# A change to a kernel

A Trainium2 kernel in raw Bass. Each change is traced through the code before it is run; then its result is given, and at the end why.

## The inputs

From the reference program:

~~~python
D_MODEL = 1024
BATCH = 1
SEQ = 256
DEPTH = 2
D_MIX = D_MODEL
HEAD_DIM = 64
N_Q_HEADS = 8
N_KV_HEADS = 2
GQA_GROUP = N_Q_HEADS // N_KV_HEADS
D_ATTN = N_Q_HEADS * HEAD_DIM
D_KV = N_KV_HEADS * HEAD_DIM
WINDOW = 128
ATT_BLOCK = 128
N_BUCKETS = 32
MAX_DISTANCE = 128
D_CONV = D_MIX // 4
CONV_WIDTH = 3
D_SGU = D_MIX // 4
SGU_GROUPS = 4
SGU_GROUP_DIM = D_SGU // SGU_GROUPS
SGU_CHUNK = 128
IN_SPLITS = (D_ATTN, D_KV, D_KV, D_CONV, D_CONV, D_CONV, D_SGU, D_SGU)
D_IN = D_ATTN + 2 * D_KV + 3 * D_CONV + 2 * D_SGU
PEER_HEADS = 8
PEER_TOPK = 16
N_KEYS = 128
N_EXPERTS = N_KEYS * N_KEYS
PEER_QDIM = 256
PEER_HALF = PEER_QDIM // 2
PEER_TOKEN_BLOCK = 128
EPS = 1e-6
NEG_INF = -1e30
CHUNK = 64
N_MIXERS = 2
N_GLA_LAYERS = (DEPTH + 1) // 2
N_LRU_LAYERS = DEPTH // 2
GLA_HEADS = 4
GLA_DK = D_MODEL // 2 // GLA_HEADS
GLA_DV = D_MODEL // GLA_HEADS
GLA_QK = GLA_HEADS * GLA_DK
GLA_VD = GLA_HEADS * GLA_DV
GLA_GATE_RANK = 16
GLA_GATE_TAU = 16.0
LRU_WIDTH = D_MODEL
def setup_inputs(seed=0):
    out = dict(first_inputs(seed))
    for name, value in second_inputs(seed + 1).items():
        if name != "x":
            out[name + "_2"] = value
    return out
def setup_inputs(seed=0):
    import zlib
    import numpy as np
    out = dict(_drawn_inputs(seed))
    spreads = {}
    factors = {'norm2_g': 3.172,
     'q_norm_g': 4.447,
     'k_norm_g': 3.824,
     'attn_sink': 12.035,
     'sgu_b': 13.806,
     'lru_b_r_2': 30.224,
     'lru_b_i_2': 8.0,
     'gla_b_gate_2': 3.655,
     'gla_norm_g_2': 3.745}
    for name, (base, spread) in spreads.items():
        noise = np.random.default_rng([zlib.crc32(name.encode()), seed]).standard_normal(out[name].shape)
        drawn = base * np.exp(spread * noise) if base else spread * noise
        out[name] = __import__('jax').numpy.asarray(drawn.astype(out[name].dtype))
    for name, factor in factors.items():
        out[name] = (out[name] * factor).astype(out[name].dtype)
    return out
~~~

## The kernel

This version passes the check below. Parts that the changes do not touch are left out, as marked.

~~~python
from contextlib import ExitStack
import numpy as np
import concourse.bass as bass
from concourse import mybir
P = 128
D = 1024
KT = D // P
T = 256
TB = T // P
DEPTH = 2
LAYERS = 2 * DEPTH
EPS = 1e-6
# ... lines 13 to 25 left out
CONV2 = 4
SLOT = 16 * P
RING = 2
TURN = 4
BANKS = 4
ADA_RING = 2
QUARTERS = 4
QT_TILES = NKEYS // QUARTERS
QT_SLOTS = QT_TILES // 2
LATE = QT_SLOTS // 2
GROUP = 512 // QT_TILES
EXP_SLOTS = 6
def plan():
    slot, unit, s, u = {}, {}, 0, 0
    def stage(name, slots, units):
        nonlocal s, u
        slot[name], unit[name] = s, u
        s += slots
        u += units
    for l in range(LAYERS):
        stage(("norm", 2 * l), 0, 1)
        stage(("mod", l), 0, 1)
        if l < DEPTH:
            stage(("q", l), 2, 2)
            stage(("kv", l), 1, 1)
# ... lines 51 to 56 stand in the diff
            stage(("PT", l), 0, 6)
            stage(("PV", l), 0, 2)
            stage(("sguT", l), 0, 1)
            stage(("attnT", l), 0, 2)
            if l == 0:
                stage(("mod_rest", l), 0, 1)
# ... lines 63 to 102 left out
SLOT_OF, UNIT_OF = plan()
COLS = {}
def _cols():
    n = 0
    for name, w in (
# ... lines 108 to 111 left out
        + [("lcw", 32), ("lcb", 8), ("lbr", 8), ("lbi", 8), ("lam", 8), ("rw", 128), ("rb", 16)]
# ... lines 113 to 118 left out
ROOM = 24576
ACT0, ACT1, TOP = 0, 8192, 16384
MT, SQ, H = ACT1, ACT1 + 2048, ACT1 + 6144
# ... lines 122 to 127 stand in the diff
          rc=23552, tmp=23808)
FIRST_CONST = 2560
GLA_CONST = 512 + 256 + 512 + 128
L2 = dict(bg=0, ng=512, wgu=768, wa=1280, qT=1408, k=2432, v=3456, gs=5504, alr=7552,
          lg=12288, e=13312, kd=14336, S=16384, o=18432, osq=20480, gam=22528, zz=22560)
L3 = dict(gate=0, xp=2048, xc=4120, r=18432, i=12288, a=14336, t=16384, m=18432, b=12288, hs=20480)
MOE = dict(cb=8192, he=0, si=2048, cT=12288)
def program(nc, x, w, ada, small, first_const, gla_const, out):
    with ExitStack() as ctx:
        def sb(name, shape, dt=F32):
            return ctx.enter_context(nc.sbuf_tensor(name, shape, dt))
        def sem(name):
            return ctx.enter_context(nc.semaphore(name))
        ring = sb("ring", [P, RING, SLOT])
        ada_ring = sb("ada_ring", [P, ADA_RING, D])
        xT = sb("xT", [P, KT, T])
        w_hi, w_lo = sb("w_hi", [P, RING, SLOT], F32R), sb("w_lo", [P, RING, SLOT], F32R)
        h_hi, h_lo = sb("h_hi", [P, KT, T], F32R), sb("h_lo", [P, KT, T], F32R)
        a_hi, a_lo = sb("a_hi", [P, 2, 512], F32R), sb("a_lo", [P, 2, 512], F32R)
        arena = sb("arena", [P, ROOM])
# ... lines 148 to 173 left out
        unit = [ctx.enter_context(nc.psum_tensor(f"unit{i}", [P, 512], F32)) for i in range(BANKS)]
        acc = [ctx.enter_context(nc.psum_tensor(f"acc{i}", [P, 512], F32)) for i in range(4)]
        slot_landed = [sem(f"slot_landed{i}") for i in range(RING)]
# ... lines 177 to 182 stand in the diff
        half_read = sem("half_read")
        hi_made, acc_read, a_hi_made, a_made = (
            sem("hi_made"), sem("acc_read"), sem("a_hi_made"), sem("a_made"))
        h_hi_made, h_made, he_made = sem("h_hi_made"), sem("h_made"), sem("he_made")
        unit_full = [sem(f"unit_full{i}") for i in range(BANKS)]
        unit_taken = [sem(f"unit_taken{i}") for i in range(BANKS)]
        dve_step, act_step, pool_step = sem("dve_step"), sem("act_step"), sem("pool_step")
        x_landed, cols_landed, const_landed = sem("x_landed"), sem("cols_landed"), sem("const_landed")
        consts_made = sem("consts_made")
        c_ready = sem("c_ready")
        x_ready, sq_ready, std_ready, h_ready = (
            sem("x_ready"), sem("sq_ready"), sem("std_ready"), sem("h_ready"))
        acc_full, o_full = sem("acc_full"), sem("o_full")
        bias_masked = sem("bias_masked")
        qk_var, qk_std, qk_ready = sem("qk_var"), sem("qk_std"), sem("qk_ready")
        yc_ready, yc_sq, yc_std = sem("yc_ready"), sem("yc_sq"), sem("yc_std")
        vn_var, vn_std, vn_ready = sem("vn_var"), sem("vn_std"), sem("vn_ready")
        lg_ready, exp_done = sem("lg_ready"), sem("exp_done")
        ys_var, ys_std, ys_ready = sem("ys_var"), sem("ys_std"), sem("ys_ready")
        ya_var, ya_std, ya_ready = sem("ya_var"), sem("ya_std"), sem("ya_ready")
        m_ready = sem("m_ready")
        best_ready, gate_exp, pick_ready = sem("best_ready"), sem("gate_exp"), sem("pick_ready")
        hot_ready = sem("hot_ready")
        z_ready, soft_done, la_ready, kd_ready = (
            sem("z_ready"), sem("soft_done"), sem("la_ready"), sem("kd_ready"))
        o_var, o_std, o_ready = sem("o_var"), sem("o_std"), sem("o_ready")
        xc_ready, lam_abs, lam_exp, lam_ready = sem("xc_ready"), sem("lam_abs"), sem("lam_exp"), sem("lam_ready")
        tanh_done, m_sq, m_root = sem("tanh_done"), sem("m_sq"), sem("m_root")
        comb_ready = sem("comb_ready")
        stored = sem("stored")
        def room(at, *shape):
            n = int(np.prod(shape))
            v = arena[:, at:at + n]
            if len(shape) == 2:
                v = v.rearrange("p (a b) -> p a b", b=shape[1])
            elif len(shape) == 3:
                v = v.rearrange("p (a b c) -> p a b c", b=shape[1], c=shape[2])
            return v
        def spread(a, axis, shape):
            return a.unsqueeze(axis).broadcast_to(shape)
        def col(name, i=None):
            at, n = COLS[name]
            return cols[:, at:at + n] if i is None else cols[:, at + i:at + i + 1]
        mT = room(MT, KT, T)
# ... lines 227 to 233 stand in the diff
        class Steps:
            def __init__(self, eng, s):
                self.eng, self.sem, self.n, self.base = eng, s, 0, 0
            def __call__(self, ins):
                self.n += 1
                ins.then_inc(self.sem, 1)
            def sync(self, back=0):
                self.eng.wait_ge(self.sem, self.base + (self.n - back))
            def enter(self, it, per):
                self.base, self.per, self.at = it * per, per, self.n
            def leave(self, times):
                assert self.n - self.at == self.per, self.n - self.at
                self.base = 0
                self.n = self.at + self.per * times
        def upto(base, it, step):
            return base if it is None else it * step + base
        def wait_full(eng, u, it=None, per=0):
            eng.wait_ge(unit_full[u % BANKS], upto(u // BANKS + 1, it, per // BANKS))
        def wait_taken(eng, u, it=None, per=0):
            eng.wait_ge(unit_taken[u % BANKS], upto(u // BANKS + 1, it, per // BANKS))
        def bank(u):
            return unit[u % BANKS]
        def wait_slot(eng, n, it=None, turn=TURN):
            eng.wait_ge(slot_landed[n % RING], upto(16 * (n // RING + 1), it, 16 * turn // RING))
# ... lines 258 to 266 left out
        def hi_part(act, n, half, it=None, turn=TURN):
            wait_slot(act, n, it, turn)
            i, c = half_of(n, half)
            nc.scalar.activation(w_hi[:, i, c], ring[:, i, c], ACT.Copy).then_inc(hi_made, 1)
        def lo_part(eng, ns, n, half, it=None, turn=TURN):
            eng.wait_ge(hi_made, upto(2 * split_index(n) + half + 1, it, 2 * turn))
            i, c = half_of(n, half)
            ns.tensor_tensor(w_lo[:, i, c], ring[:, i, c], w_hi[:, i, c].bitcast(F32),
                             ALU.subtract).then_inc((slot_read if half else half_made)[i], 1)
        def a_rest(eng, ns, count, it, step, a, src):
            eng.wait_ge(a_hi_made, upto(count, it, step))
            ns.tensor_tensor(a_lo[:, a, :], src, a_hi[:, a, :].bitcast(F32), ALU.subtract).then_inc(a_made, 1)
        def wait_half_read(eng, n, it=None, turn=TURN):
            eng.wait_ge(half_read, upto(split_index(n) + 1, it, turn))
# ... lines 281 to 294 left out
        def _(sp):
            sp.dma_start(cols[:, :], small).then_inc(cols_landed, 16)
            sp.dma_start(xT[:, :, :], x.rearrange("(k p) t -> p k t", p=P)).then_inc(x_landed, 16)
            first = ada[0].rearrange("(n a) p d -> n p a d", a=2)
            for i, at in enumerate(ADA_AT):
# ... lines 300 to 305 stand in the diff
            with sp.Fori(1, SLOT_OF["end"] // TURN) as it:
                for s in range(TURN):
                    sp.wait_ge(slot_read[s % RING], it * (TURN // RING) + s // RING)
                    sp.dma_start(ring[:, s % RING, :], w[it * TURN + s]).then_inc(slot_landed[s % RING], 16)
            sp.wait_ge(h_ready, 2 * LAYERS + 1)
            sp.dma_start(out.rearrange("(k p) t -> p k t", p=P), hT[:, :, :]).then_inc(stored, 16)
            sp.wait_ge(stored, 16)
        @block.gpsimd
        def _(pool):
            g = nc.gpsimd
            steps = Steps(pool, pool_step)
            flat = ada.rearrange("l a p d -> (l a) p d")
            def ada_load(piece, s):
# ... lines 319 to 325 stand in the diff
                steps(g.tensor_tensor(p3, p3, spread(c, 2, [P, KT, P]), ALU.mult))
                for n in (512, 256):
                    steps.sync()
                    steps(g.tensor_tensor(piece[:, 0:n], piece[:, 0:n], piece[:, n:2 * n], ALU.add))
                steps.sync()
                at = (turn * ADA_RING + s) * P
                at = slice(at, at + P) if it is None else bass.ds(it * (ADA_RING * P) + at, P)
                g.tensor_tensor((ada_sum if l else ada_rest)[:, at], piece[:, 0:P],
# ... lines 334 to 346 stand in the diff
                        ada_piece(l, turns - 1, s, None, False)
            def ada_and_rests(l):
                turns = QT_SLOTS // TURN
                assert len(stages[2:]) * turns * ADA_RING == 48
                for i, (kind, q, _) in enumerate(stages[2:]):
                    up = kind == "up"
                    act_q = arena[:, (q % 2) * 8192:(q % 2 + 1) * 8192]
                    base = QT_SLOTS * (QUARTERS * l + q)
                    def turn(it, first, last):
                        for s in range(first, first + TURN):
                            if up and not (last and s >= QT_SLOTS - 2):
                                src = act_q[:, (s + 2) * 512:(s + 3) * 512] if it is None else (
                                    act_q[:, bass.ds(it * (TURN * 512) + (s + 2) * 512, 512)])
                                a_rest(pool, g, base + s + 3, it, TURN, s % 2, src)
                            if s % 2:
                                ada_piece(l + 1, i * turns + first // TURN, s % TURN // 2, it)
                    if up:
                        for s in range(2):
                            a_rest(pool, g, base + s + 1, None, 0, s, act_q[:, s * 512:(s + 1) * 512])
                    with pool.Fori(0, turns - up) as it:
                        steps.enter(it, ADA_RING * 3)
                        turn(it, 0, False)
                    steps.leave(turns - up)
                    if up:
                        turn(None, QT_SLOTS - TURN, True)
# ... lines 372 to 383 left out
            steps(g.memset(ones[:, :], 1.0 / D))
            steps(g.memset(one[:, :], 1.0))
            steps(g.iota(iota[:, :], pattern=[[1, TOPK]], base=0, channel_multiplier=0,
                         allow_small_or_imprecise_dtypes=True))
            steps(g.iota(steps_of[:, :, :], pattern=[[1, P], [0, GROUP]], base=0, channel_multiplier=0,
                         allow_small_or_imprecise_dtypes=True))
            steps.sync()
            steps(g.affine_select(out=ident[:, :], in_=ident[:, :], compare_op=ALU.not_equal,
                                  fill=1.0, base=0, pattern=[[-1, P]], channel_multiplier=1))
            steps(g.affine_select(out=later[:, :], in_=later[:, :], compare_op=ALU.is_gt,
                                  fill=0.0, base=0, pattern=[[-1, P]], channel_multiplier=1))
            steps(g.affine_select(out=chunk_of[:, 0:1], in_=chunk_of[:, 0:1], compare_op=ALU.is_ge,
                                  fill=0.0, base=CHUNK - 1, pattern=[[0, 1]], channel_multiplier=-1))
            steps(g.affine_select(out=chunk_of[:, 1:2], in_=chunk_of[:, 1:2], compare_op=ALU.is_ge,
                                  fill=0.0, base=-CHUNK, pattern=[[0, 1]], channel_multiplier=1))
# ... lines 399 to 402 left out
            def first_masks(l):
                pool.wait_ge(const_landed, 16 * (l + 1))
                b = room(L1["bias"], HEADS, T)
                steps(g.affine_select(out=b, in_=b, compare_op=ALU.is_ge, fill=NEG, base=P,
                                      pattern=[[0, HEADS], [-1, T]], channel_multiplier=1))
                steps.sync()
                steps(g.affine_select(out=b, in_=b, compare_op=ALU.is_gt, fill=NEG, base=0,
                                      pattern=[[0, HEADS], [1, T]], channel_multiplier=-1))
                steps.sync()
                wv = room(L1["sgw"], 4, P)
                g.affine_select(out=wv, in_=wv, compare_op=ALU.is_ge, fill=0.0, base=0,
# ... lines 414 to 420 stand in the diff
                if l:
                    pool.wait_ge(x_ready, 2 * l)
                if 0 < l < DEPTH:
                    pool.dma_start(arena[:, 0:FIRST_CONST], first_const[l]).then_inc(const_landed, 16)
                    first_masks(l)
# ... lines 426 to 432 stand in the diff
                    ada_and_rests(l)
                elif l + 1 < LAYERS:
                    pool.wait_ge(x_ready, 2 * l + 1)
                    ada_loop(l + 1, 48 // ADA_RING)
        @block.tensor
        def _(pe):
# ... lines 439 to 442 left out
            def slot_mms(n, mms, ends=(), after=True):
                wait_slot(pe, n)
                ends = dict(ends)
                for i, (o, a, b, start, stop) in enumerate(mms):
# ... lines 447 to 467 left out
            def products(o, n, i, hi, lo, start, stop):
                a, b = w_hi[:, n % RING, i * P:(i + 1) * P], w_lo[:, n % RING, i * P:(i + 1) * P]
# ... lines 470 to 472 left out
            def wait_parts(n, half, it=None, turn=TURN):
                if half:
                    pe.wait_ge(slot_read[n % RING], upto(n // RING + 1, it, turn // RING))
                else:
                    pe.wait_ge(half_made[n % RING], upto(split_index(n) // RING + 1, it, turn // RING))
            def split_unit(n, u, it, per, turn=TURN, between=None):
                open_bank(u, it, per)
                for j in range(2):
                    wait_parts(n, j, it, turn)
# ... lines 482 to 489 left out
            def split_sum(n, a, it, turn=TURN):
                for j in range(2):
                    wait_parts(n, j, it, turn)
# ... lines 493 to 496 left out
            def transposes(u, srcs):
                open_bank(u)
                for i, a in enumerate(srcs):
# ... lines 500 to 510 left out
            def mod_sums(u, sums, first, n):
                open_bank(u)
                for i in range(n):
                    ins = mm(bank(u)[:, first + i:first + i + 1], sums[:, i * P:(i + 1) * P], one[:, :],
                             start=True, stop=True)
# ... lines 516 to 530 stand in the diff
            def clear_acc(n=None):
                for b in range(4):
                    ins = mm(acc[b][:, :], zeros[:, 0:P], zeros[:, :], start=True, stop=False,
# ... lines 534 to 536 left out
            def first_mixer(l):
# ... lines 538 to 547 left out
                qk = room(L1["qk"], TB, 640)
                pe.wait_ge(qk_ready, l + 1)
                u = UNIT_OF["qkT", l]
# ... lines 551 to 556 stand in the diff
                for b in range(TB):
                    wait_taken(pe, UNIT_OF["qkT", l] + 1 + b)
                    nk = P * (b + 1)
# ... lines 560 to 612 left out
            def gates(l, gq, g, it, groups, per):
                u = gate_unit(l, gq, g)
                open_bank(u, it, per)
                pe.wait_ge(hot_ready, upto((T // GROUP) * (QUARTERS * l + gq) + g + 1, it, groups))
# ... lines 617 to 754 left out
            def lru(l):
# ... lines 756 to 759 left out
                xc = room(L3["xc"], KT, T)
# ... lines 761 to 773 left out
            def moe(l):
                pe.wait_ge(h_ready, 2 * l + 2)
                u = UNIT_OF["router", l]
                at, _ = COLS["rw"]
# ... lines 778 to 804 left out
                turn = 2 * EXP_SLOTS
# ... lines 806 to 825 left out
        def _(act):
# ... lines 827 to 890 left out
            def stage(l, kind, q):
                n = SLOT_OF[kind, l, q]
                act_q = arena[:, (q % 2) * 8192:(q % 2 + 1) * 8192]
                end = n + QT_SLOTS == SLOT_OF["up", l, 3] + QT_SLOTS
                def slot(s, it, last):
                    ahead = not (end and last and s >= QT_SLOTS - 2)
                    if ahead:
                        wait_half_read(act, n + s, it)
                        hi_part(act, n + s + 2, 0, it)
                    if kind == "down":
                        u, per = down_unit(l, q, s), down_units(q, s)
                        wait_full(act, u, it, per)
                    else:
                        act.wait_ge(acc_read, upto(QT_SLOTS * (QUARTERS * l + q) + s + 1, it, TURN))
                    if ahead:
                        hi_part(act, n + s + 2, 1, it)
                    if kind == "up" and not (last and s >= QT_SLOTS - 2):
                        at = (s + 2) * 512 if it is None else bass.ds(it * (TURN * 512) + (s + 2) * 512, 512)
                        a_part(s % 2, act_q[:, at:at + 512] if it is None else act_q[:, at])
                    if kind == "down":
                        take(u, act_q[:, bass.ds(it * (TURN * 512) + s * 512, 512)], bank(u)[:, :], ACT.Gelu,
                             it, per)
                if kind == "down":
                    for first in (0, LATE):
                        with act.Fori(0, LATE // TURN) as it:
                            steps.enter(it, 1)
                            load_function(ACT.Gelu)
                            for s in range(first, first + TURN):
                                slot(s, it, False)
                        steps.leave(LATE // TURN)
                        if q == 0:
                            b = first // LATE
                            act.wait_ge(best_ready, 2 * l + b + 1)
                            af(pick[:, 2, b, :], pick[:, 2, b, :], ACT.Exp).then_inc(gate_exp, 1)
                else:
                    wait_taken(act, gate_unit(l, q, T // GROUP - 1))
                    for s in range(2):
                        a_part(s, act_q[:, s * 512:(s + 1) * 512])
                    with act.Fori(0, QT_SLOTS // TURN - 1) as it:
                        for s in range(TURN):
                            slot(s, it, False)
                    for s in range(QT_SLOTS - TURN, QT_SLOTS):
                        slot(s, None, True)
# ... lines 934 to 979 left out
            def lru(l):
# ... lines 981 to 987 left out
                xp = room(L3["xp"], KT, T + CONV2 - 1)
# ... lines 989 to 991 left out
                for name, o, bias in (("lru_r", "r", "lbr"), ("lru_i", "i", "lbi")):
                    ov = room(L3[o], KT, T)
                    for blk in range(4):
                        u = UNIT_OF[name, l] + blk
                        wait_full(act, u)
                        steps(af(ov[:, 2 * blk, :], bank(u)[:, 0:T], ACT.Sigmoid, bias=col(bias, 2 * blk)))
                        take(u, ov[:, 2 * blk + 1, :], bank(u)[:, T:2 * T], ACT.Sigmoid, bias=col(bias, 2 * blk + 1))
# ... lines 999 to 1010 left out
                act.wait_ge(m_sq, 1)
                af(room(L3["m"], 2048), room(L3["m"], 2048), ACT.Sqrt).then_inc(m_root, 1)
            def moe(l):
# ... lines 1014 to 1030 left out
                turn = 2 * EXP_SLOTS
                def experts(it, last):
                    for e in range(2):
                        m = n + EXP_SLOTS * e
                        for s in range(4):
                            us = u + 4 * e + s
                            wait_half_read(act, m + s, it, turn)
                            hi_part(act, m + s + 2, 0, it, turn)
                            wait_full(act, us, it, 8)
                            hi_part(act, m + s + 2, 1, it, turn)
# ... lines 1041 to 1046 left out
                        for s in range(2):
                            if not (last and e == 1):
                                wait_half_read(act, m + 4 + s, it, turn)
                                hi_part(act, m + EXP_SLOTS + s, 0, it, turn)
                                act.wait_ge(acc_read, it * 4 + (hidden_base(l) + 2 * e + s + 1))
                                hi_part(act, m + EXP_SLOTS + s, 1, it, turn)
# ... lines 1053 to 1068 left out
        def _(dve):
            v = nc.vector
            steps = Steps(dve, dve_step)
# ... lines 1072 to 1086 stand in the diff
                                steps.sync(1 if k < KT - 1 else 1 - i % 2)
                                ins = stt(o, a, c[:, k:k + 1], o, ALU.mult, ALU.add)
                            if k < KT - 1:
# ... lines 1090 to 1095 stand in the diff
            def take_mods(u, l, first, end):
                wait_full(dve, u)
                at, _ = COLS["b_ada", l]
                took(tt(mod[:, first:end], bank(u)[:, first:end], cols[:, at + first:at + end], ALU.add), u)
                wait_taken(dve, u)
            def mods(l):
                if l:
                    dve.wait_ge(x_ready, 2 * l)
                take_mods(UNIT_OF["mod", l], l, 0, 48 if l else FIRST)
# ... lines 1105 to 1107 left out
            def norm(i):
                u = UNIT_OF["norm", i]
                wait_full(dve, u)
                took(ts(rstd[:, :], bank(u)[:, 0:T], EPS, None, ALU.add), u)
                dve.wait_ge(std_ready, i + 1)
                steps(v.reciprocal(rstd[:, :], rstd[:, :]))
# ... lines 1114 to 1118 left out
                for k in range(KT):
                    if i < 2 * LAYERS:
                        sh = (i % 2) * 24 + k
                        ins = ts(hT[:, k, :], hT[:, k, :], gain[:, i % 2, k:k + 1], mod[:, sh:sh + 1],
                                 ALU.mult, ALU.add)
                    else:
                        ins = ts(hT[:, k, :], hT[:, k, :], col("final_g", k), None, ALU.mult)
                    if k < KT - 1:
                        steps(ins)
# ... lines 1128 to 1134 stand in the diff
                    wait_full(dve, u)
                    for j in range(2):
                        d = 2 * s + j
                        ins = stt(xT[:, d, :], bank(u)[:, j * T:(j + 1) * T], mod[:, 16 + d:17 + d],
                                  xT[:, d, :], ALU.mult, ALU.add)
# ... lines 1140 to 1146 left out
            def acc_residual(l):
                dve.wait_ge(acc_full, l + 1)
                for d in range(KT):
                    ins = stt(xT[:, d, :], acc[d // 2][:, (d % 2) * T:(d % 2 + 1) * T],
                              mod[:, 40 + d:41 + d], xT[:, d, :], ALU.mult, ALU.add)
# ... lines 1152 to 1154 left out
            def var(o, i, scale):
                return ts(o, i, scale, EPS, ALU.mult, ALU.add)
            def first_mixer(l):
# ... lines 1158 to 1163 stand in the diff
                qsq = room(SQ, TB * 640)
                qf = room(L1["qk"], TB * 640)
                steps(tt(qsq, qf, qf, ALU.mult))
                steps.sync()
                rs = st[:, 0, 0:20]
                steps(v.tensor_reduce(rs, room(SQ, 20, HD), AX, ALU.add))
# ... lines 1170 to 1176 left out
                for b in range(TB):
                    steps(v.tensor_reduce(st[:, 2, 8 + 4 * b:12 + 4 * b],
                                          suv[:, b, 256:512].rearrange("p (g c) -> p g c", c=64), AX, ALU.add))
                steps.sync()
                steps(ts(mu, mu, 1.0 / 64, None, ALU.mult))
# ... lines 1182 to 1190 left out
                steps(v.tensor_reduce(st[:, 2, 0:8], room(L1["sq3"], 8, 64), AX, ALU.add))
# ... lines 1192 to 1194 left out
                steps(v.reciprocal(rs, rs))
                steps.sync()
                q3 = room(L1["qk"], 20, HD)
                tt(q3, q3, spread(rs, 2, [P, 20, HD]), ALU.mult).then_inc(qk_ready, 1)
                dve.wait_ge(vn_std, l + 1)
                steps(v.reciprocal(st[:, 2, 0:8], st[:, 2, 0:8]))
                steps.sync()
                tt(vn3, vn3, spread(st[:, 2, 0:8], 2, [P, 8, 64]), ALU.mult).then_inc(vn_ready, 1)
                z, cc = room(L1["z"], 2, T + 2), room(L1["cc"], 2, T)
                yc, cb = room(L1["yc"], 2, T), room(L1["cb"], 2, T)
                steps(v.memset(z[:, :, 0:2], 0.0))
                u = UNIT_OF["conv", l]
                wait_taken(dve, u)
                wait_taken(dve, u + 1)
# ... lines 1209 to 1212 left out
                for j in range(3):
                    for k in range(2):
                        w_j = col(("cw", l), 2 * j + k)
                        if j == 0:
                            steps(ts(yc[:, k, :], z[:, k, 0:T], w_j, None, ALU.mult))
                        else:
                            steps.sync(1)
# ... lines 1220 to 1225 stand in the diff
                for b in range(TB):
# ... lines 1227 to 1232 stand in the diff
                u = UNIT_OF["scores", l]
                for b in range(TB):
# ... lines 1235 to 1237 left out
                    for c in range(HEADS // per):
                        wait_full(dve, u)
                        took(tt(lg[:, c * per:(c + 1) * per, 0:nk],
                                bank(u)[:, :].rearrange("p (h s) -> p h s", s=nk),
                                bias[:, c * per:(c + 1) * per, T - nk:T], ALU.add), u)
# ... lines 1243 to 1251 left out
                    ts(st[:, 3, 8 * b:8 * b + 8], top, -1.0, None, ALU.mult).then_inc(lg_ready, 1)
                u = UNIT_OF["conv_sum", l]
                wait_full(dve, u)
                took(ts(room(L1["rc"], T), bank(u)[:, 0:T], float(D) / 256, EPS, ALU.mult, ALU.add), u)
# ... lines 1256 to 1258 left out
                for b in range(TB):
                    ins = tt(ys[:, b, :].rearrange("p (g c) -> p g c", c=64),
                             bank(u)[:, b * 256:(b + 1) * 256].rearrange("p (g c) -> p g c", c=64),
                             spread(col(("sb", l)), 2, [P, 4, 64]), ALU.add)
# ... lines 1263 to 1269 left out
                for b in range(TB):
                    steps(v.tensor_tensor_reduce(out=s3[:, b * 256:(b + 1) * 256], in0=ys[:, b, :],
                                                 in1=ys[:, b, :], scale=1.0, scalar=0.0, op0=ALU.mult,
                                                 op1=ALU.add, accum_out=st[:, 1, 20 + b:21 + b]))
# ... lines 1274 to 1276 left out
                for b in range(TB):
                    dve.wait_ge(exp_done, 2 * l + b + 1)
                    den = st[:, 4, 8 * b:8 * b + 8]
                    steps(tt(den, den, st[:, 5, 8 * b:8 * b + 8], ALU.add))
                    steps.sync()
                    steps(v.reciprocal(den, den))
# ... lines 1283 to 1289 left out
                    steps(v.tensor_tensor_reduce(out=s3[:, 0:512], in0=ya[:, b, :],
                                                 in1=ya[:, b, :], scale=1.0, scalar=0.0, op0=ALU.mult,
                                                 op1=ALU.add, accum_out=st[:, 1, 24 + b:25 + b]))
# ... lines 1293 to 1295 left out
                steps(v.reciprocal(st[:, 1, 20:22], st[:, 1, 20:22]))
# ... lines 1297 to 1299 left out
                steps(v.reciprocal(st[:, 1, 24:26], st[:, 1, 24:26]))
# ... lines 1301 to 1304 left out
                steps(v.reciprocal(rc, rc))
# ... lines 1306 to 1392 left out
            def build(l, gq, g, it, groups):
                at = pickT[:, :, bass.ds(it * (groups * GROUP) + g * GROUP, GROUP)] if it is not None else (
# ... lines 1395 to 1413 left out
            def stage(l, kind, q, gq):
                n = SLOT_OF[kind, l, q]
                end = kind == "up" and q == QUARTERS - 1
                if gq is not None:
                    wait_taken(dve, down_unit(l, gq, QT_SLOTS - 1))
                def slot(s, it, last):
                    ahead = not (end and last and s >= QT_SLOTS - 2)
                    if ahead:
                        lo_part(dve, v, n + s + 2, 0, it)
                    if gq is not None:
                        wait_full(dve, gate_unit(l, gq, s), it, TURN)
                        if not (last and s == QT_SLOTS - 1):
                            build(l, gq, s + 1, it, TURN)
                        gate(l, gq, s, it, TURN, TURN)
                    if ahead:
                        lo_part(dve, v, n + s + 2, 1, it)
                if kind == "down":
                    with dve.Fori(0, QT_SLOTS // TURN) as it:
                        for s in range(TURN):
                            slot(s, it, False)
                    return
                if gq is not None:
                    build(l, gq, 0, None, 0)
                with dve.Fori(0, QT_SLOTS // TURN - 1) as it:
                    steps.enter(it, 0 if gq is None else 2 * TURN)
                    for s in range(TURN):
                        slot(s, it, False)
                steps.leave(QT_SLOTS // TURN - 1)
                for s in range(QT_SLOTS - TURN, QT_SLOTS):
                    slot(s, None, True)
            def peer(l):
# ... lines 1445 to 1467 left out
                groups, turns = 2 * TURN, LATE // TURN
# ... lines 1469 to 1484 left out
            def gla(l):
# ... lines 1486 to 1493 left out
                stt(e, zz, -1.0, zz, ALU.mult, ALU.max).then_inc(z_ready, 1)
# ... lines 1495 to 1510 left out
                for c in range(T // CHUNK):
                    if c >= 2:
                        dve.wait_ge(o_full, c - 1)
                    for a in range(2):
# ... lines 1515 to 1519 left out
                        else:
                            for h in range(2 * a, 2 * a + 2):
                                ins = stt(S[:, c % 2, h, :], S[:, (c - 1) % 2, h, :],
                                          gam[:, 4 * h + c:4 * h + c + 1],
                                          bank(ua)[:, (h % 2) * GDV:(h % 2 + 1) * GDV], ALU.mult, ALU.add)
# ... lines 1525 to 1540 left out
                steps(v.tensor_reduce(rs, room(L2["osq"], 8, GDV), AX, ALU.add))
# ... lines 1542 to 1545 left out
                steps(v.reciprocal(rs, rs))
# ... lines 1547 to 1557 left out
            def lru(l):
                lam, s, s2, p = col("lam"), st[:, 2, 0:8], st[:, 2, 8:16], st[:, 2, 16:24]
                stt(st[:, 0, 8:16], lam, -1.0, lam, ALU.mult, ALU.max).then_inc(lam_abs, 1)
                xp = room(L3["xp"], KT, T + CONV2 - 1)
                steps(v.memset(xp[:, :, 0:CONV2 - 1], 0.0))
                dve.wait_ge(lam_exp, 1)
                steps(ts(s, st[:, 0, 0:8], 2.0, None, ALU.add))
                steps.sync()
                steps(v.reciprocal(s, s))
# ... lines 1567 to 1571 left out
                steps(ts(p, s2, 1.0 / 15, 1.0 / 13, ALU.mult, ALU.add))
                for n in (11, 9, 7, 5, 3, 1):
# ... lines 1574 to 1576 left out
                    steps(ts(p, p, 1.0 / n, None, ALU.add))
                steps.sync()
                steps(tt(p, p, s, ALU.mult))
                steps(ts(s2, lam, -1.0, 0.0, ALU.mult, ALU.max))
                steps.sync()
                steps(stt(p, p, 2.0, s2, ALU.mult, ALU.add))
                steps.sync()
                ts(st[:, 1, 0:8], p, -8.0, None, ALU.mult).then_inc(lam_ready, 1)
# ... lines 1585 to 1597 stand in the diff
                            else:
                                steps(ins)
                a, i_, t, m = (room(L3[n], 2048) for n in ("a", "i", "t", "m"))
                b_, hs = room(L3["b"], KT, T), room(L3["hs"], KT, T)
                dve.wait_ge(xc_ready, 1)
                for n in range(4):
# ... lines 1604 to 1616 stand in the diff
                a3 = room(L3["a"], KT, T)
                for k in range(KT):
                    steps(v.tensor_tensor_scan(hs[:, k, :], a3[:, k, :], b_[:, k, :], 0.0, ALU.mult, ALU.add))
# ... lines 1620 to 1623 left out
            def route(l):
# ... lines 1625 to 1627 left out
                steps(tt(biased.rearrange("p (b e) -> p b e", b=TB), scores.rearrange("p (b e) -> p b e", b=TB),
                         spread(col("rb"), 1, [P, TB, EXPERTS]), ALU.add))
# ... lines 1630 to 1632 left out
                for i, (e, op) in enumerate(((0, ALU.max), (0, ALU.min), (2, ALU.max), (2, ALU.min))):
# ... lines 1634 to 1643 left out
                steps(tt(gs[:, :, 0:4], r3[:, 0:8].rearrange("p (b e) -> p b e", b=TB),
                         r3[:, 24:32].rearrange("p (b e) -> p b e", b=TB), ALU.add))
# ... lines 1646 to 1656 left out
                for b in range(TB):
                    steps(ts(pickg[:, 4 * b:4 * b + 4], iota[:, 0:4], top[:, 16 + b:17 + b], None, ALU.is_equal))
                steps.sync()
                steps(ts(pickg[:, 8:16], pickg[:, 0:8], 1.0, -NEG, ALU.subtract, ALU.mult))
                steps(tt(r2.rearrange("p (g e) -> p g e", e=4), x4, spread(pickg[:, 0:8], 2, [P, 8, 4]), ALU.mult))
                steps.sync()
                steps(tt(r2.rearrange("p (g e) -> p g e", e=4), r2.rearrange("p (g e) -> p g e", e=4),
                         spread(pickg[:, 8:16], 2, [P, 8, 4]), ALU.add))
# ... lines 1665 to 1673 left out
                for b in range(TB):
                    steps(ts(r3[:, 16 * b:16 * b + 16], iota[:, 0:16], top[:, 16 + 2 * b:17 + 2 * b], None,
                             ALU.is_equal))
                steps.sync()
                for b in range(TB):
                    steps(stt(r3[:, 16 * b:16 * b + 16], iota[:, 0:16], top[:, 17 + 2 * b:18 + 2 * b],
                              r3[:, 16 * b:16 * b + 16], ALU.is_equal, ALU.add))
# ... lines 1681 to 1684 left out
                steps(v.tensor_reduce(top[:, 20:22], r3b, AX, ALU.add))
                steps.sync()
                steps(v.reciprocal(top[:, 20:22], top[:, 20:22]))
# ... lines 1688 to 1690 left out
            def moe(l):
# ... lines 1692 to 1701 left out
                turn = 2 * EXP_SLOTS
# ... lines 1703 to 1711 left out
                def experts(it, last):
                    for e in range(2):
                        m = n + EXP_SLOTS * e
                        base = hidden_base(l) + 2 * e
                        take_rest(m + 2, it, turn)
                        take_rest(m + 3, it, turn)
                        hidden(e, 0, it)
                        take_rest(m + 4, it, turn)
                        a_rest(dve, v, base + 1, it, 4, 0, he[:, 0, :])
                        take_rest(m + 5, it, turn)
                        hidden(e, 1, it)
                        a_rest(dve, v, base + 2, it, 4, 1, he[:, 1, :])
                        for s in range(2):
                            if not (last and e == 1):
                                take_rest(m + EXP_SLOTS + s, it, turn)
# ... lines 1727 to 1729 left out
                    experts(it, True)
                acc_residual(l)
            dve.wait_ge(consts_made, 1)
# ... lines 1733 to 1739 stand in the diff
                residual(l)
                norm(2 * l + 1)
# ... lines 1742 to 1756 left out
def _stream(i):
# ... lines 1758 to 1761 left out
    for l in range(DEPTH):
# ... lines 1763 to 1778 left out
        for e in range(EXPERTS):
            ex[e, 0:4:2] = _tiles(gate[e])
            ex[e, 1:4:2] = _tiles(up_[e])
            ex[e, 4:6] = dn[e].reshape(2, 2, P, D).transpose(0, 2, 1, 3).reshape(2, P, SLOT)
# ... lines 1783 to 1792 left out
    put(("lru_g", l), _tiles(a[:, 0:D]))
    put(("lru_x", l), _tiles(a[:, D:2 * D]))
# ... lines 1795 to 1798 left out
def _ada(i):
    a = np.concatenate([i["w_ada"], i["ada_w_2"]])
    return np.ascontiguousarray(a.reshape(LAYERS, KT, P, 48, P).transpose(0, 3, 2, 1, 4).reshape(
        LAYERS, 48, P, D))
def _small(i):
    t = np.zeros((P, NCOLS), np.float32)
    def put(name, a):
        at, n = COLS[name]
        t[:, at:at + n] = a
# ... lines 1808 to 1812 left out
    for l in range(LAYERS):
        first, m = l < DEPTH, l % DEPTH
# ... lines 1815 to 1865 left out
~~~

## The check

Each version is built for the chip and then run in the instruction-level simulator with its race detector on. The run must end, and the outputs must be finite and agree with the reference within bounds. A version can fail by a data race, a semaphore race, a deadlock, NaN or inf, wrong values, a read of memory that it has not written, or a refusal by the build. The simulator fills memory that was never written with NaN and refuses most reads of bytes that still belong to an earlier tile.

## Change 1, to the kernel above

~~~diff
--- before.py
+++ after.py
@@ -51,6 +51,8 @@
             stage(("sgu", l), 2, 2)
             stage(("conv", l), 3, 3)
             stage(("qkT", l), 0, 3)
+            if l == 0:
+                stage(("mod_next", l), 0, 1)
             stage(("scores", l), 0, 6)
             stage(("conv_sum", l), 0, 1)
             stage(("mix", l), 0, 1)
@@ -122,6 +124,8 @@
 CAND, HOT = TOP + 4096, TOP + 6144
 ADA_AT = (2560, 4608, 6656, 12288, 14336, 18432, 20480, 22528)
 FIRST = 2 * len(ADA_AT)
+ADA_AT_2 = (8192, 12288, 18432, 20480)
+SECOND = 2 * 2 * len(ADA_AT_2)
 SPLIT = 8 * QT_SLOTS
 L1 = dict(bias=0, sgw=2048, qk=2560, v=3840, suv=4096, cb=5120, cc=5632, z=6144, yc=6660, kT=7172,
           vn=7428, lg=12288, pp=14336, pT=16384, qT=19456, ya=20480, ys=21504, sq2=22016, sq3=22528,
@@ -177,6 +181,7 @@
         slot_read = [sem(f"slot_read{i}") for i in range(RING)]
         ada_landed = [sem(f"ada_landed{i}") for i in range(ADA_RING)]
         ada0_landed = [sem(f"ada0_landed{i}") for i in range(len(ADA_AT))]
+        batch_landed = [[sem(f"batch{b}_landed{i}") for i in range(len(ADA_AT_2))] for b in range(2)]
         ada0_done = sem("ada0_done")
         ada_done = sem("ada_done")
         half_made = [sem(f"half_made{i}") for i in range(RING)]
@@ -227,7 +232,7 @@
         sq = room(SQ, KT, T)
         hT = room(H, KT, T)
         ada_sum = arena[:, TOP:TOP + 6 * D]
-        ada_rest = w_lo[:, :, :].rearrange("p a b -> p (a b)").bitcast(F32)
+        ada_rest = w_lo[:, 0, :].bitcast(F32)
         ohi = room(HOT, 1024).bitcast(BF16).rearrange("p (i t) -> p i t", t=GROUP)
         ohj = room(HOT + 1024, 768).bitcast(BF16).rearrange("p (c j t) -> p c j t", c=3, t=GROUP)
         eqj = room(HOT + 1792, 256).bitcast(BF16).rearrange("p (j t) -> p j t", t=GROUP)
@@ -300,6 +305,9 @@
                 sp.dma_start(room(at, 2, D), first[i]).then_inc(ada0_landed[i], 16)
             for n in range(RING):
                 sp.dma_start(ring[:, n, :], w[n]).then_inc(slot_landed[n], 16)
+            sp.wait_ge(ada0_done, FIRST // 2)
+            for i, at in enumerate(ADA_AT_2):
+                sp.dma_start(room(at, 2, D), first[FIRST // 2 + i]).then_inc(batch_landed[0][i], 16)
             for n in range(RING, TURN):
                 sp.wait_ge(slot_read[n % RING], n // RING)
                 sp.dma_start(ring[:, n % RING, :], w[n]).then_inc(slot_landed[n % RING], 16)
@@ -319,7 +327,7 @@
                 pool.dma_start(ada_ring[:, s, :], flat[piece]).then_inc(ada_landed[s], 16)
             def ada_piece(l, turn, s, it, load=True):
                 c = cact[:, l // DEPTH, :]
-                base = turn + ((48 - FIRST) // ADA_RING + 48 // ADA_RING * (l - 1) if l else 0)
+                base = turn + ((48 - FIRST - SECOND) // ADA_RING + 48 // ADA_RING * (l - 1) if l else 0)
                 pool.wait_ge(ada_landed[s], upto(16 * (base + 1), it, 16))
                 piece = ada_ring[:, s, :]
                 p3 = piece.rearrange("p (k d) -> p k d", d=P)
@@ -334,13 +342,13 @@
                                 piece[:, P:2 * P], ALU.add).then_inc(ada_done, 1)
                 if load:
                     pool.wait_ge(ada_done, upto(base * ADA_RING + s + 1, it, ADA_RING))
-                    ada_load(upto(FIRST + (base + 1) * ADA_RING + s, it, ADA_RING), s)
-            def ada_loop(l, turns):
+                    ada_load(upto(FIRST + SECOND + (base + 1) * ADA_RING + s, it, ADA_RING), s)
+            def ada_loop(l, turns, first=0):
                 last = l + 1 == LAYERS
                 with pool.Fori(0, turns - last) as it:
                     steps.enter(it, ADA_RING * 3)
                     for s in range(ADA_RING):
-                        ada_piece(l, 0, s, it)
+                        ada_piece(l, first, s, it)
                 steps.leave(turns - last)
                 if last:
                     for s in range(ADA_RING):
@@ -414,7 +422,7 @@
                                 pattern=[[0, 4], [1, P]], channel_multiplier=-1).then_inc(bias_masked, 1)
             pool.dma_start(arena[:, 0:FIRST_CONST], first_const[0]).then_inc(const_landed, 16)
             for s in range(ADA_RING):
-                ada_load(FIRST + s, s)
+                ada_load(FIRST + SECOND + s, s)
             first_masks(0)
             pool.wait_ge(c_ready, 1)
             for l in range(LAYERS):
@@ -426,7 +434,14 @@
                 elif l == DEPTH:
                     pool.dma_start(arena[:, 0:GLA_CONST], gla_const).then_inc(const_landed, 16)
                 if l == 0:
-                    ada_loop(0, (48 - FIRST) // ADA_RING)
+                    turns = (48 - FIRST - SECOND) // ADA_RING
+                    n = len(ADA_AT_2)
+                    ada_loop(0, 2)
+                    pool.wait_ge(ada0_done, FIRST // 2 + n)
+                    for i, at in enumerate(ADA_AT_2):
+                        pool.dma_start(room(at, 2, D), ada[0].rearrange("(n a) p d -> n p a d", a=2)[
+                            FIRST // 2 + n + i]).then_inc(batch_landed[1][i], 16)
+                    ada_loop(0, turns - 2, 2)
                 if l < DEPTH:
                     take_apart(l)
                     pool.wait_ge(pick_ready, l + 1)
@@ -516,15 +531,15 @@
                 ins.then_inc(unit_full[u % BANKS], 1)
             def mods(l):
                 if l:
-                    pe.wait_ge(ada_done, 48 * (l + 1) - FIRST)
+                    pe.wait_ge(ada_done, 48 * (l + 1) - FIRST - SECOND)
                     mod_sums(UNIT_OF["mod", l], ada_sum, 0, 48)
                 else:
                     pe.wait_ge(ada0_done, len(ADA_AT))
                     mod_sums(UNIT_OF["mod", l], ada_sum, 0, FIRST)
             def out_proj(l):
                 if l == 0:
-                    pe.wait_ge(ada_done, 48 - FIRST)
-                    mod_sums(UNIT_OF["mod_rest", 0], ada_rest, FIRST, 48 - FIRST)
+                    pe.wait_ge(ada_done, 48 - FIRST - SECOND)
+                    mod_sums(UNIT_OF["mod_rest", 0], ada_rest, FIRST + SECOND, 48 - FIRST - SECOND)
                 pe.wait_ge(m_ready, l + 1)
                 for s in range(4):
                     feature_slot(SLOT_OF["out", l] + s, UNIT_OF["out", l] + s, mT)
@@ -551,6 +566,9 @@
                 transposes(u, [qk[:, b, 512:640] for b in range(TB)])
                 for b in range(TB):
                     transposes(u + 1 + b, [qk[:, b, i * P:(i + 1) * P] for i in range(4)])
+                if l == 0:
+                    pe.wait_ge(ada0_done, (FIRST + SECOND) // 2)
+                    mod_sums(UNIT_OF["mod_next", 0], ada_sum, FIRST, SECOND)
                 qT, kT = room(L1["qT"], TB, 4, P), room(L1["kT"], T)
                 u = UNIT_OF["scores", l]
                 wait_taken(pe, UNIT_OF["qkT", l])
@@ -1072,15 +1090,15 @@
             ts, tt, stt = v.tensor_scalar, v.tensor_tensor, v.scalar_tensor_tensor
             def took(ins, u):
                 ins.then_inc(unit_taken[u % BANKS], 1)
-            def ada_first():
+            def ada_pairs(rooms, landed, sums):
                 c = cact[:, 0, :]
-                for pair in range(0, len(ADA_AT), 2):
+                for pair in range(0, len(rooms), 2):
                     for k in range(KT):
                         for i in range(pair, pair + 2):
                             if k == 0:
-                                dve.wait_ge(ada0_landed[i], 16)
-                            o = ada_sum[:, i * 256:(i + 1) * 256].rearrange("p (a c) -> p a c", c=P)
-                            a = room(ADA_AT[i], 2, D)[:, :, k * P:(k + 1) * P]
+                                dve.wait_ge(landed[i], 16)
+                            o = sums[:, i * 256:(i + 1) * 256].rearrange("p (a c) -> p a c", c=P)
+                            a = rooms[i][:, :, k * P:(k + 1) * P]
                             if k == 0:
                                 ins = ts(o, a, c[:, 0:1], None, ALU.mult)
                             else:
@@ -1090,6 +1108,9 @@
                                 steps(ins)
                             else:
                                 ins.then_inc(ada0_done, 1)
+            def ada_batch(b):
+                ada_pairs([room(at, 2, D) for at in ADA_AT_2], batch_landed[b],
+                          ada_sum[:, b * D:(b + 1) * D])
             def gain_of(i, l, g):
                 steps(stt(gain[:, i, :], mod[:, 8 + 24 * i:16 + 24 * i], 1.0, col((g, l)), ALU.add, ALU.mult))
                 steps.sync()
@@ -1128,7 +1149,7 @@
                 ins.then_inc(h_ready, 1)
             def residual(l):
                 if l == 0:
-                    take_mods(UNIT_OF["mod_rest", 0], 0, FIRST, 48)
+                    take_mods(UNIT_OF["mod_rest", 0], 0, FIRST + SECOND, 48)
                     gain_of(1, 0, "g2")
                 for s in range(4):
                     u = UNIT_OF["out", l] + s
@@ -1158,6 +1179,8 @@
                 qk, suv = room(L1["qk"], TB, 640), room(L1["suv"], TB, 512)
                 s3 = room(L1["sq3"], 1024)
                 og = col(("og", l))
+                if l == 0:
+                    ada_batch(0)
                 wait_taken(dve, UNIT_OF["q", l])
                 wait_taken(dve, UNIT_OF["q", l] + 1)
                 wait_taken(dve, UNIT_OF["kv", l])
@@ -1220,6 +1243,8 @@
                             steps(stt(yc[:, k, :], z[:, k, j:j + T], w_j, yc[:, k, :], ALU.mult, ALU.add))
                 steps.sync()
                 tt(yc, yc, cb, ALU.mult).then_inc(yc_ready, 1)
+                if l == 0:
+                    ada_batch(1)
                 u = UNIT_OF["qkT", l]
                 wait_full(dve, u)
                 took(ts(room(L1["kT"], T), bank(u)[:, 0:T], col(("gk", l)), None, ALU.mult), u)
@@ -1227,6 +1252,8 @@
                     wait_full(dve, u + 1 + b)
                     took(ts(room(L1["qT"], TB, 512)[:, b, :], bank(u + 1 + b)[:, :], col(("gq", l)),
                             float(HD) ** -0.5, ALU.mult, ALU.mult), u + 1 + b)
+                if l == 0:
+                    take_mods(UNIT_OF["mod_next", 0], 0, FIRST, FIRST + SECOND)
                 dve.wait_ge(bias_masked, l + 1)
                 bias = room(L1["bias"], HEADS, T)
                 sink = col(("sink", l))
@@ -1585,13 +1612,13 @@
                 xc = room(L3["xc"], KT, T)
                 for i in range(4):
                     wait_taken(dve, UNIT_OF["lru_x", l] + i)
-                for j in range(CONV2):
-                    for k in range(KT):
-                        w_j = col("lcw", 8 * j + k)
-                        if j == 0:
-                            steps(ts(xc[:, k, :], xp[:, k, 0:T], w_j, col("lcb", k), ALU.mult, ALU.add))
-                        else:
-                            steps.sync(KT - 1)
+                    for j in range(CONV2):
+                        for k in range(2 * i, 2 * i + 2):
+                            w_j = col("lcw", 8 * j + k)
+                            if j == 0:
+                                steps(ts(xc[:, k, :], xp[:, k, 0:T], w_j, col("lcb", k), ALU.mult, ALU.add))
+                                continue
+                            steps.sync(1)
                             ins = stt(xc[:, k, :], xp[:, k, j:j + T], w_j, xc[:, k, :], ALU.mult, ALU.add)
                             if j == CONV2 - 1 and k == KT - 1:
                                 ins.then_inc(xc_ready, 1)
@@ -1604,13 +1631,11 @@
                     wait_taken(dve, UNIT_OF["lru_i", l] + n)
                 steps(tt(room(L3["b"], 2048), room(L3["xc"], 2048), i_, ALU.mult))
                 dve.wait_ge(tanh_done, 1)
-                steps(ts(m, t, -1.0, 1.0, ALU.mult, ALU.add))
-                steps.sync()
-                steps(v.reciprocal(m, m))
-                steps.sync()
-                steps(stt(m, t, -2.0, m, ALU.mult, ALU.mult))
-                steps.sync()
-                ts(m, m, 1e-34, None, ALU.max).then_inc(m_sq, 1)
+                steps(tt(m, a, a, ALU.mult))
+                steps.sync()
+                steps(stt(m, m, 1.0, t, ALU.add, ALU.mult))
+                steps.sync()
+                ts(m, m, -1.0, 1e-34, ALU.mult, ALU.max).then_inc(m_sq, 1)
                 dve.wait_ge(m_root, 1)
                 steps(tt(room(L3["b"], 2048), room(L3["b"], 2048), m, ALU.mult))
                 steps.sync()
@@ -1733,7 +1758,7 @@
             dve.wait_ge(cols_landed, 16)
             dve.wait_ge(x_landed, 16)
             dve.wait_ge(c_ready, 1)
-            ada_first()
+            ada_pairs([room(at, 2, D) for at in ADA_AT], ada0_landed, ada_sum)
             for l in range(LAYERS):
                 norm(2 * l)
                 (first_mixer if l < DEPTH else gla if l == DEPTH else lru)(l)
~~~

### Trace

1. The diff, in order.
 - `plan()`: one PSUM unit `mod_next` for l == 0, between `qkT` and `scores`.
 - `ADA_AT_2` and `SECOND = 16`: four arena rooms of 2048 floats.
 - Eight semaphores `batch_landed`.
 - `ada_rest` is now only `w_lo` slot 0.
 - SP loads batch 0 after `ada0_done` 8.
 - Pool: new bases, `ada_loop(..., first)`, batch 1 DMAs.
 - PE: new `ada_done` counts and `mod_sums` for `mod_next`.
 - DVE: `ada_pairs`, `ada_batch(0)`, `ada_batch(1)`, `take_mods` for columns 16..31, and the rest from 32.
 - LRU: convolution regrouped per unit, and a new formula for `m`.

2. Piece arithmetic. FIRST = 16, SECOND = 16, so 16 pieces remain, 16*128 = 2048 floats, exactly `w_lo[:, 0, :]`. The turns are 16/2 = 8, run as 2 + 6. In the second loop with `first=2`, trip 0 gives base 2, wait 16*3 = 48, columns (4+s)*128. Trip 5 gives base 7, wait 128, columns (14+s)*128, ending at 2048. The load there is 32+16+s = 48+s, the first pieces of layer 1. Layer 1 base is 8, layer 2 is 32. PE waits 16 for layer 0 and 64 for layer 1, matching 16 + 48. This closes.

3. Batch indices. `first[8+i]` gives pairs 8..11 and Pool's `FIRST // 2 + n + i` gives 12..15: pieces 16..31. `ada_batch(0)` writes arena 16384..17408 and batch 1 writes 17408..18432; `mod_sums(..., ada_sum, FIRST, SECOND)` reads 16384..18432 into bank columns 16..31. `ada0_done` goes 8, 12, 16, and PE waits for 16. `take_mods(..., FIRST, FIRST + SECOND)` reads the same columns. All of `mod` is written as 0..15, 16..31, 32..47.

4. RAW inside `ada_pairs`. At k = 1, i even, `sync(1)` leaves only the odd accumulator's step open. At k = 7, the even one uses `sync(1)`, and the odd one `sync(0)`, since the even k = 7 instruction increments `ada0_done` instead. Each accumulator's k = 6 write is covered.

5. Is the old `ada_sum` still being read by PE when batch 0 writes it? `take_mods(UNIT_OF["mod", 0])` does `wait_full(dve, u)`, after PE's last matmul. Ordered before `first_mixer`.

6. Can this deadlock? SP's wait for 8 needs from SP only the first loads, already issued. DVE batch 0 needs SP's four loads. Pool runs two turns and waits for 12, then issues batch 1. DVE consumes it before taking qkT units, and PE waits for 16 only after issuing the transposes. No cycle. The added unit shifts later bank numbers by one, and the counts come from `u // BANKS`. Eight semaphores are a small growth.

7. Batch 0 rooms are 8192..10240, 12288..14336, 18432..20480, 20480..22528. Norm squares occupy 10240..12288 and hT 14336..16384, both clear. Old first-batch rooms there have been read once `ada0_done` is 8. No overlap in the window up to `ada_batch(0)`.

8. Batch 1 rooms are the same and stay live until the last stt of `ada_batch(1)`. Which L1 rooms overlap? lg 12288 is written by DVE afterwards; pp is at 14336; pT at 16384 follows the scores; qT at 19456 is written by DVE after its own reads; ya 20480 and ys 21504 come later; mT 8192 comes later. That leaves `sq2=22016`, 512 floats, 22016..22528, the tail of room 3 (piece a=1, k = 4..7).

9. Who writes sq2, and when? yc has 2*256 = 512 floats, the size of sq2, and the conv chain has semaphores `yc_ready`, `yc_sq`, `yc_std`. The printed DVE code uses sq3 for vn, ys and ya squares and announces yc by `tt(yc, yc, cb, ALU.mult).then_inc(yc_ready, 1)`. A `yc_ready` handoff implies another engine squares yc, and ScalarE is the natural one. The writing line itself is left out.

10. `ada_batch(1)` stands after the line that increments `yc_ready`. From then on a ScalarE square gated by `yc_ready` may write 22016..22528 while Pool's DMA into 20480..22528 lands or DVE reads it. DVE processes room 3 in the second pair, so its reads of k = 4..7 are at the very end of the batch. The Trainium skill (architecture page) says engines are parallel and synchronize only through semaphores. No printed wait holds that square behind `ada0_done` 16. Only a ScalarE order that places the square after a `lg_ready` wait would close it; that order is not printed, while `yc_ready` precedes the scores in the data flow.

11. LRU convolution. For i = 0, k = 0, 1: j = 0 issues two steps and j = 1 waits with `sync(1)`, covering the same k two back. Trip i = 3 ends at k = 7, j = 3 with `xc_ready`. Each trip waits for unit i, which feeds k = 2i and 2i+1. The memset of xp was followed by syncs. This holds.

12. New m. With t = tanh(x), a = e^x: (a²+1)t = e^(2x)−1, so the negation gives 1−e^(2x), equal to the old −2t/(1−t). Is a final at `tanh_done`? m (18432) overlays r, and the old code also wrote m straight after `tanh_done`, so an exp that reads r had to be finished by then. The ACT lines are left out, but the overlay supports this. The three operations are separated by syncs.

13. Weighing: counts, indices, units and algebra hold. The exposed spot is room 3 of batch 1 over sq2, freed to its writer by `yc_ready` before the batch is consumed. The forecast is an unordered access there, reported as a data race, with doubt because the ScalarE order is unseen.

Verdict before the run: it fails with a data race (chance of passing: 42 in 100).

### Result

The version failed with a data race.

~~~text
RaceCondition: Single-core race (core 0)
WRITE(arena) without proper synchronization with prior op WRITE(arena) that updates batch1_landed3 to 16, but this WRITE only waited on batch1_landed3 >= 0. The prior op is SDMA packets on SWDGE queue 0 (qPoolDynamic) engines 0,1,2,3,4,5,6,7,8,9,10,11,12,13,14,15 (#10 on engine 0).
Prior Instruction I-232 :  PL DMACopy out=[dt.float32@arena_set+20480:[[24576, 128], [1024, 2], [1, 1024]]] in=[dt.float32@ada_set+3932160:[[1024, 128], [131072, 2], [1, 1024]]] queue=qPoolDynamic mode=Copy oob_is_err=True cce_op=AluOpType.bypass single_packet=False ant_dge_precooked=False  update:S[batch1_landed3]+=16
Current Instruction I-11630 : ACT Activation wait:S[yc_ready]>=1 out=[dt.float32@arena_set+22016:[[24576, 128], [1, 512]]] in=[dt.float32@arena_set+6660:[[24576, 128], [1, 512]], 0, 1, 0] func=ActivationFunctionType.Square  update:S[yc_sq]++1
~~~

## Trying a fix

Steps 8 to 10 found it: I-232 is Pool's batch 1 DMA into 20480..22528, and I-11630 is the ScalarE square that writes 22016..22528, released by `yc_ready` alone. The batch must be consumed before VectorE's `yc_ready` increment, so that this existing wait covers both the landing and the last reads.

~~~diff
--- before.py
+++ after.py
@@ -1242,8 +1242,8 @@
                             steps.sync(1)
                             steps(stt(yc[:, k, :], z[:, k, j:j + T], w_j, yc[:, k, :], ALU.mult, ALU.add))
-                steps.sync()
-                tt(yc, yc, cb, ALU.mult).then_inc(yc_ready, 1)
                 if l == 0:
                     ada_batch(1)
+                steps.sync()
+                tt(yc, yc, cb, ALU.mult).then_inc(yc_ready, 1)
                 u = UNIT_OF["qkT", l]
                 wait_full(dve, u)
~~~

VectorE now waits for all four `batch_landed[1]` and finishes its reads before `yc_ready`, so the square is ordered behind both. The following `steps.sync()` still covers the convolution chain. Pool needs only `ada0_done` 12 from batch 0, so no wait cycle appears, and no count changes. A ScalarE write to another batch room before `yc_ready`, or a fault in the LRU formula whose ScalarE lines are left out, could still show. Both look unlikely. Chance of passing: 86 in 100.

The patched version failed with a data race.

~~~text
RaceCondition: Single-core race (core 0)
WRITE(arena) without proper synchronization with prior op READ(arena) which is DVE instruction #163, but this WRITE is only synchronized with DVE instructions through #162.
Prior Instruction I-15198 : DVE TensorScalarPtr wait:S[dve_step]>=139 out=[dt.float32@arena_set+17920:[[24576, 128], [1, 256]]] in=[dt.float32@arena_set+19328:[[24576, 128], [1024, 2], [1, 128]], dt.float32@cact_set+7:[[16, 128], [1, 1]], dt.float32@arena_set+17920:[[24576, 128], [1, 256]]] op0=AluOpType.mult reverse0=False op1=AluOpType.add reverse1=False apply_transpose=False is_tensor_scalar_addr=False is_scalar_tensor_tensor=True is_tensor_tensor_scan=False negate_second_output=False  update:S[ada0_done]++1
[cut]
~~~

### A second try, on top of the first

The run shows the first fault gone and a second one uncovered. Prior instruction I-15198, DVE #163, is the k = 7 step of batch 1, i = 2: it writes 17408 + 512 = 17920 and reads 19328 = 18432 + 7·128, plus 20352..20480 for a = 1. It increments `ada0_done`, not `dve_step`, so the following `steps.sync()` covers only #162, the last k = 6 step. The current instruction is cut from the message. It is likely VectorE's own `qT` write with b = 1, at 19968..20480: nothing waited for between the batch and that line proves #163 done, and PE's transposes wait only for the earlier `qk_ready`. A repair must wait for the batch's closing instructions. A wait on `ada0_done` at the end of `ada_batch` does that, for batch 0 as well, before any room is reused.

~~~diff
--- before.py
+++ after.py
@@ -1112,4 +1112,5 @@
                 ada_pairs([room(at, 2, D) for at in ADA_AT_2], batch_landed[b],
                           ada_sum[:, b * D:(b + 1) * D])
+                dve.wait_ge(ada0_done, FIRST // 2 + (b + 1) * len(ADA_AT_2))
             def gain_of(i, l, g):
                 steps(stt(gain[:, i, :], mod[:, 8 + 24 * i:16 + 24 * i], 1.0, col((g, l)), ALU.add, ALU.mult))
~~~

The waits are for 12 after batch 0 and 16 after batch 1, exactly the increments VectorE has issued by then, so neither can block forever. They cover all k = 7 reads before `yc_ready` and before `qT` is written. No step count changes. The remaining risks are that the cut message names another writer, or that a further fault hides behind it, for instance whether `tanh_done` covers `a`, since the ScalarE lines of the LRU are unseen. Chance of passing: 85 in 100.

The patched version passed the check.

The run confirms that both reported faults are gone; it was not on a chip. It does not prove the writer behind the second message. The patch cures the order, giving up the overlap of `ada_batch(1)` with the square. The wait after batch 0 was not tested alone. In the second try, "wait only for the earlier `qk_ready`" leaves out the `open_bank(u)` inside `transposes`, whose body is left out.

## Why change 1 failed

The first rule comes from the first message: a second write is ordered behind a DMA's write by a wait chain that covers the DMA's full semaphore count. Before the change no second batch was loaded into the arena, so `yc_ready` had no landing to cover.

The second rule is that, off TensorE, an engine's own program order does not show an earlier compute instruction's reads to be finished. A wait of that engine that can be met only after that instruction has finished, such as one that counts it or a later compute instruction of the same engine, or an explicit drain has to stand between. `steps.sync()` counts `dve_step` alone, and the closing k = 7 instructions increment `ada0_done`. The first patch left no counted step between them and the `qT` lines. For the batch loaded at the start, `norm` still issues a counted `reciprocal` before it finishes `hT`.

A chip would be exposed to the first fault too. The DMA page says that only the full 16 means that the data landed, and the architecture page says that engines are ordered by semaphores alone. A late DMA would overwrite the squares, or the Square would overwrite ada weights not yet multiplied. Which of these happens is not run. Whether a chip would meet the second fault is not shown either: the likely writer is VectorE itself, its queue is strict FIFO, and the `yc` multiply and the `kT` write stand between the read and that write.

The trace in hindsight. Steps 8 and 10 decided the first fault: the exact overlap, and no wait that holds the square back. Steps 9 and 10 rested on the unprinted ScalarE line; the message supplies it, a `Square` that reads 6660 (yc) and is gated by `yc_ready`. That settles the doubt about a placement after `lg_ready`. The second fault was not named. Step 8 rested `qT` on VectorE's order "after its own reads", and step 4 noted that the k = 7 instructions increment `ada0_done` without asking what later shows them finished. Step 12 inferred that `a` is final at `tanh_done`, its ACT lines being left out; the patched version keeps that formula and passed.

To carry over. When a DMA borrows rooms of a shared arena, list every later buffer overlapping each room, and check that some wait of that buffer's writer can be met only after the DMA has landed and the borrowing engine has read the room. Where the writer is the borrowing engine itself, check that one of its waits before the write can be met only after the last reading instruction has finished, or that an explicit drain stands between.
